# A change to a kernel

A Trainium2 kernel in Tile. Each change is traced through the code before it is run; then its result is given, and at the end why.

## The inputs

From the reference program:

~~~python
D_MODEL = 1024
BATCH = 1
SEQ = 1024
DEPTH = 2
DEC_BATCH = 1
DEC_SEQ = 64
PAST_LEN = 512
CHUNK = 64
N_MIXERS = 2
N_CONV_LAYERS = (DEPTH + 1) // 2
N_MLA_LAYERS = DEPTH // 2
CONV_WIDTH = 3
CONV_DIM = D_MODEL
N_HEADS = 16
QK_NOPE_DIM = 64
QK_ROPE_DIM = 32
V_HEAD_DIM = 64
QK_DIM = QK_NOPE_DIM + QK_ROPE_DIM
Q_LORA_RANK = 256
KV_LORA_RANK = 128
MLA_GATE_DIM = N_HEADS * V_HEAD_DIM
MLA_IN_DIM = Q_LORA_RANK + KV_LORA_RANK + QK_ROPE_DIM + MLA_GATE_DIM
ROPE_THETA = 10000.0
Q_BLOCK = 128
EPS = 1e-6
SM_SCALE = QK_DIM ** -0.5
NEG_INF = -1e30
kernel_name = "hybrid_shortconv_mla_stream_step"
_drawn_inputs = setup_inputs
def setup_inputs(seed: int = 0) -> dict:
    key = jax.random.key(seed)
    ks = jax.random.split(key, 20)
    f32 = jnp.float32
    def nrm(k, shape, scale):
        return jax.random.normal(k, shape, f32) * scale
    return {
        "x_prompt": nrm(ks[0], (BATCH, SEQ, D_MODEL), 1.0),
        "x_sample": nrm(ks[1], (DEC_BATCH, DEC_SEQ, D_MODEL), 1.0),
        "state_conv": nrm(ks[2], (N_CONV_LAYERS, DEC_BATCH, CONV_WIDTH - 1, CONV_DIM), 1.0),
        "cache_ckv": nrm(ks[3], (N_MLA_LAYERS, DEC_BATCH, PAST_LEN, KV_LORA_RANK), 1.0),
        "cache_krope": nrm(ks[4], (N_MLA_LAYERS, DEC_BATCH, PAST_LEN, QK_ROPE_DIM), 1.0),
        "norm_g": 1.0 + nrm(ks[5], (DEPTH, D_MODEL), 0.05),
        "final_norm_g": 1.0 + nrm(ks[6], (D_MODEL,), 0.05),
        "conv_w_in": nrm(ks[7], (N_CONV_LAYERS, D_MODEL, 4 * CONV_DIM), D_MODEL ** -0.5),
        "conv_w": nrm(ks[8], (N_CONV_LAYERS, CONV_WIDTH, CONV_DIM), CONV_WIDTH ** -0.5),
        "conv_w_out": nrm(ks[9], (N_CONV_LAYERS, CONV_DIM, D_MODEL), CONV_DIM ** -0.5),
        "mla_w_in": nrm(ks[10], (N_MLA_LAYERS, D_MODEL, MLA_IN_DIM), D_MODEL ** -0.5),
        "mla_q_norm_g": 1.0 + nrm(ks[11], (N_MLA_LAYERS, Q_LORA_RANK), 0.05),
        "mla_w_qb": nrm(ks[12], (N_MLA_LAYERS, Q_LORA_RANK, N_HEADS * QK_DIM), Q_LORA_RANK ** -0.5),
        "mla_kv_norm_g": 1.0 + nrm(ks[13], (N_MLA_LAYERS, KV_LORA_RANK), 0.05),
        "mla_w_kvb": nrm(ks[14], (N_MLA_LAYERS, KV_LORA_RANK, N_HEADS * (QK_NOPE_DIM + V_HEAD_DIM)), KV_LORA_RANK ** -0.5),
        "mla_w_out": nrm(ks[15], (N_MLA_LAYERS, MLA_GATE_DIM, D_MODEL), MLA_GATE_DIM ** -0.5),
    }
def setup_inputs(seed=0):
    import zlib
    import numpy as np
    out = dict(_drawn_inputs(seed))
    spreads = {}
    factors = {'cache_krope': 3.106, 'mla_q_norm_g': 8.0}
    for name, (base, spread) in spreads.items():
        noise = np.random.default_rng([zlib.crc32(name.encode()), seed]).standard_normal(out[name].shape)
        drawn = base * np.exp(spread * noise) if base else spread * noise
        out[name] = __import__('jax').numpy.asarray(drawn.astype(out[name].dtype))
    for name, factor in factors.items():
        out[name] = (out[name] * factor).astype(out[name].dtype)
    return out
~~~

## The kernel

This version passes the check below. Parts that the changes do not touch are left out, as marked.

~~~python
from contextlib import ExitStack
import numpy as np
import concourse.bass as bass
import concourse.tile as tile
from concourse import mybir
from concourse.masks import make_identity
from concourse._compat import with_exitstack
F32 = mybir.dt.float32
F32R = mybir.dt.float32r
I32 = mybir.dt.int32
AF = mybir.ActivationFunctionType
ALU = mybir.AluOpType
AX = mybir.AxisListType
PSUM = bass.MemoryType.PSUM
D = 1024
SEQ = 1024
DEC = 64
PAST = 512
T = SEQ + DEC
P = 128
KD = D // P
H = 16
NOPE, ROPE, VD = 64, 32, 64
QKD = NOPE + ROPE
QL, KVL = 256, 128
EPS = 1e-6
SM_SCALE = QKD ** -0.5
KEYS_S = PAST + DEC
CH = 64
NQT = SEQ // P
MASK_ROWS = SEQ // P
C_ST, C_CW, C_NG, C_FG, C_QG, C_KG = 0, 16, 40, 56, 64, 66
N_SMALL = 67
def r32(ap):
    return ap.bitcast(F32)
@with_exitstack
def kernel_body(ctx, tc, xT, small, w1, w2, w3, w3r, wpair, wqr, wv, wkT, w4,
# ... lines 38 to 40 left out
    V, A, G, PE, SP = nc.vector, nc.scalar, nc.gpsimd, nc.tensor, nc.sync
    x1_d = nc.dram_tensor("x1_scratch", (KD, P, T), F32, kind="Internal").ap()
    qr_d = nc.dram_tensor("qr_scratch", (2, H, ROPE, T), F32, kind="Internal").ap()
    const = ctx.enter_context(tc.tile_pool(name="const", bufs=1))
    pool_ps = [tc.alloc_tile_pool(name="ps_a", bufs=1, space=PSUM)]
    wp = [tc.alloc_tile_pool(name="wpool", bufs=1, side="right")]
    cnt = [0]
    def nm(s):
        cnt[0] += 1
        return f"{s}_{cnt[0]}"
    banks = {"g": 8}
    def gps(tag="g"):
        return pool_ps[0].tile([P, 512], F32, tag=tag, name=nm(tag), bufs=banks[tag])
    def sps():
        return pool_ps[0].tile([P, 1024], F32, tag="s", name=nm("s"), bufs=banks["s"])
    def new_psum(name, **tags):
        pool_ps[0].release()
        pool_ps[0] = tc.alloc_tile_pool(name=name, bufs=1, space=PSUM, reuse_waits="tile")
        banks.clear()
        banks.update(tags)
    sm = const.tile([P, N_SMALL + 2], F32, name="sm")
    SP.dma_start(out=sm[:, :N_SMALL], in_=small)
    ident = const.tile([P, P], F32, name="ident")
    make_identity(nc, ident)
    ones = const.tile([P, P], F32, name="ones")
    V.memset(ones, 1.0)
    gq = sm[:, N_SMALL:N_SMALL + 2]
    V.tensor_scalar_mul(gq, sm[:, C_QG:C_QG + 2], SM_SCALE)
    WN = [1024]
    def load_w(src, n, view=None, into=None, lo_engine=None):
        raw = wp[0].tile([P, WN[0]], F32, tag="wraw", name=nm("wraw"), bufs=3)
        if into is None:
            hi = wp[0].tile([P, WN[0]], F32R, tag="whi", name=nm("whi"), bufs=2)
            lo = wp[0].tile([P, WN[0]], F32R, tag="wlo", name=nm("wlo"), bufs=2)
        else:
            hi, lo = into
        dst = raw[:, :n] if view is None else view(raw[:, :n])
        SP.dma_start(out=dst, in_=src)
        A.copy(out=hi[:, :n], in_=raw[:, :n])
        (lo_engine or G).tensor_sub(lo[:, :n], raw[:, :n], r32(hi[:, :n]))
        return hi, lo
    def mm(ps, lhsT, rhs, start, stop):
        PE.matmul(ps, lhsT, rhs, start=start, stop=stop)
    def gemm(ps, wh, wl, xh, xl, nk):
        for k in range(nk):
            mm(ps, wh(k), xh(k), k == 0, False)
            mm(ps, wh(k), xl(k), False, False)
            mm(ps, wl(k), xh(k), False, k == nk - 1)
    def rstd(accs, out, n, width, tag="g"):
        offs = list(range(0, width - P, P)) + [width - P]
        nb = len(offs)
        p_ = gps(tag)
        for j, o in enumerate(offs):
            for i, acc in enumerate(accs):
                mm(p_[:, j:j + 1], acc[:, o:o + P], ones[:, 0:1], i == 0, i == len(accs) - 1)
        v, y, t = (const.tile([P, 9], F32, tag=k, name=nm(k), bufs=1)[:, :nb] for k in ("rsv", "rsy", "rst"))
        V.tensor_scalar(v, p_[:, :nb], 1.0 / n, EPS, op0=ALU.mult, op1=ALU.add)
        V.tensor_scalar(t.bitcast(I32), v.bitcast(I32), 1, None, op0=ALU.logical_shift_right)
        V.tensor_scalar(y.bitcast(I32), t.bitcast(I32), -1.0, float(0x5F3759DF), op0=ALU.mult, op1=ALU.add)
        for _ in range(3):
            V.tensor_mul(t, y, y)
            V.scalar_tensor_tensor(t, t, -0.5, v, op0=ALU.mult, op1=ALU.mult)
            V.scalar_tensor_tensor(y, t, 1.5, y, op0=ALU.add, op1=ALU.mult)
        return lambda: spread(y, offs, out, width, tag)
    def spread(y, offs, out, width, tag):
        nb = len(offs)
        for j0 in range(0, nb, 4):
            p_ = gps(tag)
            b0 = offs[j0]
            for j in range(j0, min(j0 + 4, nb)):
                dg = const.tile([P, P], F32, tag="dg", name=nm("dg"), bufs=2)
                V.tensor_scalar_mul(dg, ident, y[:, j:j + 1])
                o = offs[j] - b0
                mm(p_[:, o:o + P], ones, dg, True, True)
            b1 = min(b0 + 512, width)
            A.copy(out=out[:, b0:b1], in_=p_[:, :b1 - b0])
    CHK = [(0, 384), (384, 768), (768, T)]
    pX = tc.alloc_tile_pool(name="pX", bufs=1, side="right")
    XH = pX.tile([P, KD, T], F32R, name="XH")
    XL = pX.tile([P, KD, T], F32R, name="XL")
    p1 = tc.alloc_tile_pool(name="p1", bufs=1)
    YH = p1.tile([P, KD, T], F32R, name="YH")
    YL = p1.tile([P, KD, T], F32R, name="YL")
    rb = p1.tile([P, T], F32, name="rb")
    rb2 = p1.tile([P, T], F32, name="rb2")
    nconv = p1.tile([P, KD, 4], F32, name="nconv")
    def load_x(c):
        c0, c1 = CHK[c]
        n = c1 - c0
        for k in range(KD):
            s = p1.tile([P, 384], F32, tag="xst", name=nm("xst"), bufs=4)
# ... lines 132 to 137 left out
            else:
                q = p1.tile([P, 384], F32, tag="tA", name=nm("sq"), bufs=2)
                A.activation(out=q[:, :n], in_=s[:, :n], func=AF.Square)
                V.tensor_add(rb[:, c0:c1], rb[:, c0:c1], q[:, :n])
    def finish_x(c):
        c0, c1 = CHK[c]
        end = rstd([rb[:, c0:c1]], rb[:, c0:c1], D, c1 - c0)
        def rest():
            end()
            V.tensor_mul(rb2[:, c0:c1], rb[:, c0:c1], rb[:, c0:c1])
        return rest
    def conv_mm(c, W):
        c0, c1 = CHK[c]
        n = c1 - c0
        wh, wl = W
        ps_ = gps()
        gemm(ps_[:, :n],
             lambda k: wh[:, k * P:(k + 1) * P], lambda k: wl[:, k * P:(k + 1) * P],
             lambda k: XH[:, k, c0:c1], lambda k: XL[:, k, c0:c1], KD)
        return ps_
    def conv_evac(ct, u, zt, part, c, ps_):
        c0, c1 = CHK[c]
# ... lines 160 to 172 left out
        elif part == 3:
            z = p1.tile([P, 384], F32, tag="tZ", name=nm("z"), bufs=3)
# ... lines 175 to 178 left out
        else:
            z = zt[c]
            cv = p1.tile([P, 384], F32, tag="tC", name=nm("cv"), bufs=2)
# ... lines 182 to 192 left out
    PARTS = [1, 2, 3, 0]
    for ct in range(KD):
        u = p1.tile([P, SEQ + DEC + 4], F32, tag="u", name=nm("u"), bufs=2)
# ... lines 196 to 198 left out
        if ct == 0:
            W = {}
# ... lines 201 to 217 left out
        else:
            for part in PARTS:
                W = load_w(w1[ct][part], 1024)
                for c in range(3):
                    conv_evac(ct, u, zt, part, c, conv_mm(c, W))
    SP.dma_start(out=o_conv, in_=nconv.rearrange("p a b -> p (a b)"))
    acc1 = const.tile([P, T], F32, name="acc1")
    for dt in range(KD):
        wh, wl = load_w(w2[dt], 1024)
        xr = p1.tile([P, T + 4], F32, tag="u", name=nm("xr"), bufs=2)
        SP.dma_start(out=xr[:, :T], in_=xT[dt])
        g = sm[:, C_NG + 8 + dt:C_NG + 9 + dt]
        for c, (c0, c1) in enumerate(CHK):
# ... lines 231 to 240 left out
            else:
                q = p1.tile([P, 384], F32, tag="tA", name=nm("sq"), bufs=2)
                A.activation(out=q[:, :n], in_=xr[:, c0:c1], func=AF.Square)
                V.tensor_add(acc1[:, c0:c1], acc1[:, c0:c1], q[:, :n])
        SP.dma_start(out=x1_d[dt], in_=xr[:, :T])
    p1.release()
    new_psum("ps_b", z=2, g=2, s=2)
    ZQ, ZS = 1, (1, 1, 2, 1, 1, 1)
    pz = tc.alloc_tile_pool(name="pz", bufs=1, reuse_waits="tile")
    SZ = pz.tile([P, KD, T], F32, name="SZ")
    pq = tc.alloc_tile_pool(name="pq", bufs=1, reuse_waits="tile")
    QNH = pq.tile([P, 2, SEQ], F32R, name="QNH")
    QNL = pq.tile([P, 2, SEQ], F32R, name="QNL")
    CKH = pq.tile([P, SEQ], F32R, name="CKH")
    CKL = pq.tile([P, SEQ], F32R, name="CKL")
    KR = pq.tile([P, SEQ], F32R, name="KR")
    KR64 = slice(64, 96)
    p3 = tc.alloc_tile_pool(name="p3", bufs=1, reuse_waits="tile")
    QNS = p3.tile([P, 2, 2, DEC], F32R, name="QNS")
    CSH = p3.tile([P, KEYS_S], F32R, name="CSH")
    CSL = p3.tile([P, KEYS_S], F32R, name="CSL")
    CNH = p3.tile([P, 5, P], F32R, name="CNH")
    CNL = p3.tile([P, 5, P], F32R, name="CNL")
    KSR = p3.tile([96, KEYS_S], F32R, name="KSR")
    QSR = p3.tile([96, H, DEC], F32R, name="QSR")
    p3t = tc.alloc_tile_pool(name="p3t", bufs=1, reuse_waits="tile")
# ... lines 267 to 270 left out
    SP.dma_start(out=cosb, in_=cosT)
    SP.dma_start(out=sinb, in_=sinT)
    SHUF = [(i + 16) % 32 for i in range(32)]
    r1 = acc1
    def xg(ps, wh, wl, c0, c1):
        gemm(ps, lambda k: wh[:, k * P:(k + 1) * P], lambda k: wl[:, k * P:(k + 1) * P],
             lambda k: XH[:, k, c0:c1], lambda k: XL[:, k, c0:c1], KD)
    def split(hi, lo, src):
        A.copy(out=hi, in_=src)
        V.tensor_sub(lo, src, r32(hi))
    def z_stream():
        W = {0: load_w(w3[3], 1024)}
# ... lines 283 to 298 left out
    def Z(n):
        for _ in range(n):
            next(zs, None)
    end = rstd([acc1], r1, D, T)
    lat = {}
    def latent_mm(f, c):
        c0, c1 = CHK[c]
        if c == 0:
            lat[f] = load_w(w3[f], 1024)
        ps = gps("z")[:, :c1 - c0]
        xg(ps, *lat[f], c0, c1)
        return ps
    def latent_evac(f, c, ps):
        c0, c1 = CHK[c]
        V.tensor_mul(ql[f][:, c0:c1], ps, r1[:, c0:c1])
    held = [latent_mm(0, 0), latent_mm(0, 1)]
# ... lines 315 to 321 left out
    bq = p3t.tile([P, T], F32, name="bq")
    A.activation(out=aq, in_=ql[0], func=AF.Square)
    A.activation(out=bq, in_=ql[1], func=AF.Square)
    latent_evac(2, 0, latent_mm(2, 0))
    end = rstd([aq, bq], aq, QL, T)
# ... lines 327 to 332 left out
    A.activation(out=bq, in_=ql[2], func=AF.Square)
    wr = wp[0].tile([P, 1024], F32, tag="wraw", name="wr_raw", bufs=3)
    SP.dma_start(out=wr[:, :KD * ROPE], in_=w3r)
    wrs = wp[0].tile([P, 1024], F32R, tag="whi", name="wrs", bufs=2)
# ... lines 337 to 339 left out
    for c, (c0, c1) in enumerate(CHK):
        n = c1 - c0
        ps = gps("z")
# ... lines 343 to 345 left out
        t1 = p3t.tile([P, 512], F32, tag="qt1", name=nm("kt1"), bufs=2)[:ROPE]
        t2 = p3t.tile([P, 512], F32, tag="qt2", name=nm("kt2"), bufs=2)[:ROPE]
        A.copy(out=t1[:, :n], in_=ps[ROPE:2 * ROPE, :n])
# ... lines 349 to 357 left out
    end = rstd([bq], bq, KVL, T)
    SP.dma_start(out=o_kr, in_=kr)
    split(KR[0:32, :], KR[32:64, :], kr[:, :SEQ])
    def q_rope(g, c):
        c0, c1 = [(0, 512), (512, 1024), (1024, T)][c]
        n = c1 - c0
        if c != 1:
            raw = wp[0].tile([P, 1024], F32, tag="wraw", name=nm("wraw"), bufs=3)
            wh = p3t.tile([P, 256], F32R, tag="wqh", name=nm("wqh"), bufs=2)
            wl = p3t.tile([P, 256], F32R, tag="wql", name=nm("wql"), bufs=2)
# ... lines 368 to 370 left out
        wh, wl = lat["q"]
        ps = gps()
# ... lines 373 to 377 left out
        t1 = p3t.tile([P, 512], F32, tag="qt1", name=nm("qt1"), bufs=2)
        t2 = p3t.tile([P, 512], F32, tag="qt2", name=nm("qt2"), bufs=2)
# ... lines 380 to 383 left out
        qh = p3t.tile([P, 512], F32R, tag="qrh", name=nm("qrh"), bufs=2)
        qlo = p3t.tile([P, 512], F32R, tag="qrl", name=nm("qrl"), bufs=1)
        A.copy(out=qh[:, :n], in_=t1[:, :n])
# ... lines 387 to 392 left out
    for s, rows in ((0, slice(0, 32)), (1, slice(32, 64)), (0, slice(64, 96))):
        SP.dma_start(out=r32(QSR[rows]), in_=qr_d[s, :, :, SEQ:].rearrange("h r t -> r h t"))
# ... lines 395 to 397 left out
    SP.dma_start(out=o_ckv, in_=ql[2])
    SP.dma_start(out=kall[:, :PAST], in_=kropeT)
    V.tensor_copy(kall[:, PAST:], kr[:, SEQ:])
    A.copy(out=KSR[0:32, :], in_=kall)
    A.copy(out=KSR[32:64, :], in_=kall)
    V.tensor_sub(KSR[64:96, :], kall, r32(KSR[32:64, :]))
    craw = wp[0].tile([P, 1024], F32, tag="wraw", name="craw", bufs=3)
    SP.dma_start(out=craw[:, :PAST], in_=cacheT)
    SP.dma_start(out=craw[:, PAST:], in_=cacheN)
    A.copy(out=CSH[:, :PAST], in_=craw[:, :PAST])
    G.tensor_sub(CSL[:, :PAST], craw[:, :PAST], r32(CSH[:, :PAST]))
    cn3 = craw[:, PAST:].rearrange("p (j f) -> p j f", f=P)
    A.copy(out=CNH[:, 0:4, :], in_=cn3)
# ... lines 411 to 416 left out
    ps = gps()
    PE.transpose(out=ps[:DEC, :P], in_=ql[2][:, SEQ:], identity=ident)
    split(CNH[:DEC, 4, :], CNL[:DEC, 4, :], ps[:DEC, :P])
    p3t.release()
    pS = tc.alloc_tile_pool(name="pS", bufs=1, reuse_waits="tile")
    def softmax(S3, n, Pt, rows=P):
        st = const.tile([P, 4], F32, tag="st", name=nm("st"), bufs=4)
        V.tensor_reduce(out=st[:, 0:1], in_=S3, axis=AX.XY, op=ALU.max, negate=True)
        A.activation(out=Pt, in_=S3, func=AF.Exp, bias=st[:, 0:1], accum_out=st[:, 1:2])
        V.reciprocal(st[:, 2:3], st[:, 1:2])
        G.tensor_scalar(Pt, Pt, st[:, 2:3], 1.0, op0=ALU.mult, op1=ALU.mult)
    PSH = pS.tile([P, 5, 2 * P], F32R, name="PSH")
    PSL = pS.tile([P, 5, 2 * P], F32R, name="PSL")
    os_ = const.tile([P, 8, DEC], F32, name="os_")
    def add_halves(out, ps3):
        A.copy(out=out, in_=ps3[:, :, 1, :])
        V.tensor_add(out, ps3[:, :, 0, :], out)
    def sample_q(half):
        wh, wl = load_w(wpair[4 * half:4 * half + 4, :, 0:256].rearrange("h p f -> p h f"), 1024,
                        lambda t: t.rearrange("p (h f) -> p h f", f=256))
        ps = gps()
# ... lines 438 to 443 left out
        t = pS.tile([P, 4, DEC], F32, tag="qt", name=nm("qst"))
        add_halves(t, ps.rearrange("p (j a t) -> p j a t", a=2, t=DEC))
        QS = pS.tile([P, 4, 2, DEC], F32R, tag="QS", name=nm("QS"))
        split(QS[:, :, 0, :], QS[:, :, 1, :], t)
        return QS
    def sample_quarter(qd, QS):
        raw = wp[0].tile([P, 1024], F32, tag="wraw", name=nm("wraw"), bufs=3)
        wsh = pS.tile([P, 2, 256], F32R, tag="wsh", name=nm("wsh"))
        wsl = pS.tile([P, 2, 256], F32R, tag="wsl", name=nm("wsl"))
        raw = raw[:, :512].rearrange("p (a f) -> p a f", a=2)
        for a, src in enumerate((wkT, wv)):
            SP.dma_start(out=raw[:, a, :], in_=src[:, qd * 256:(qd + 1) * 256])
        A.copy(out=wsh, in_=raw)
# ... lines 457 to 467 left out
        t = pS.tile([P, 4, DEC], F32, tag="qt", name=nm("qat"))
# ... lines 469 to 471 left out
        QAH = pS.tile([P, 4, DEC], F32R, tag="qh", name=nm("QAH"))
        QAL = pS.tile([P, 4, DEC], F32R, tag="ql", name=nm("QAL"))
# ... lines 474 to 477 left out
        for g in range(2):
            S = sps()
# ... lines 480 to 489 left out
            Pt = pS.tile([P, KEYS_S], F32, tag="Ps", name=nm("Ps"), bufs=2)
# ... lines 491 to 493 left out
        for g in range(2):
# ... lines 495 to 499 left out
            tp = gps()
            PE.transpose(out=tp[:DEC, :P], in_=Pt[:, PAST:], identity=ident)
            split(PSH[:DEC, 4, g * P:(g + 1) * P], PSL[:DEC, 4, g * P:(g + 1) * P], tp[:DEC, :P])
            Z(ZS[3 + g])
        ps = gps()
        for j in range(5):
            r = slice(0, P if j < 4 else DEC)
            mm(ps[:, :256], CNH[r, j, :], PSH[r, j, :], j == 0, False)
            mm(ps[:, :256], CNH[r, j, :], PSL[r, j, :], False, False)
            mm(ps[:, :256], CNL[r, j, :], PSH[r, j, :], False, j == 4)
        OLH = pS.tile([P, 2 * P], F32R, tag="qh", name=nm("OLH"))
        OLL = pS.tile([P, 2 * P], F32R, tag="ql", name=nm("OLL"))
        split(OLH, OLL, ps[:, :256])
        Z(ZS[5])
        ps = gps()
        for j in range(2):
            o = ps[:, j * P:(j + 1) * P]
            mm(o, wvh[:, j * P:(j + 1) * P], OLH[:, j * P:(j + 1) * P], True, False)
            mm(o, wvh[:, j * P:(j + 1) * P], OLL[:, j * P:(j + 1) * P], False, False)
            mm(o, wvl[:, j * P:(j + 1) * P], OLH[:, j * P:(j + 1) * P], False, True)
        p4 = ps[:, :256].rearrange("p (j a t) -> p j a t", a=2, t=DEC)
        for a in range(2):
            rows = slice(64 * a, 64 * a + 64)
            A.copy(out=os_[rows, 2 * qd:2 * qd + 2, :], in_=p4[rows, :, a, :])
    for qd in range(4):
        if qd % 2 == 0:
            QS = sample_q(qd // 2)
        sample_quarter(qd, QS)
    pS.release()
    p3.release()
    NQ = 3
    QB, KB = {}, {}
    pk = tc.alloc_tile_pool(name="pk", bufs=1, reuse_waits="tile")
    for i in (0, 1):
        KB[i] = pk.tile([P, 2, SEQ], F32R, name=f"KB{i}")
        QB[i] = pk.tile([P, 2, SEQ], F32R, name=f"QB{i}")
    MR = slice(96, 96 + MASK_ROWS)
    def fixed_rows(i):
        mst = pk.tile([P, 2, 512], F32R, tag="stg", name=nm("mst"), bufs=2)
        m2 = r32(mst).rearrange("p a b -> p (a b)")
        SP.dma_start(out=m2[0:MASK_ROWS], in_=qmask)
        SP.dma_start(out=m2[32:32 + MASK_ROWS], in_=kmask)
        V.tensor_copy(QB[i][MR, 0, :], m2[0:MASK_ROWS])
        V.tensor_copy(KB[i][MR, 0, :], m2[32:32 + MASK_ROWS])
        V.tensor_copy(KB[i][KR64, 0, :], r32(KR[0:32, :]))
        V.tensor_copy(KB[i][KR64, 1, :], r32(KR[32:64, :]))
    for i in (0, 1):
        fixed_rows(i)
    def gen_qk(hp):
        wh, wl = load_w(wpair[hp], 384)
        for j in range(2):
            h = 2 * hp + j
            for s in range(2):
                SP.dma_start(out=r32(QB[h % NQ][KR64, s, :]), in_=qr_d[s, h, :, :SEQ])
        def step(kind, c):
            cs = slice(c * 512, (c + 1) * 512)
            ps = gps()
            if kind == "k":
                gemm(ps, lambda k: wh[:, 256:384], lambda k: wl[:, 256:384],
                     lambda k: CKH[:, cs], lambda k: CKL[:, cs], 1)
            else:
                gemm(ps, lambda k: wh[:, k * P:(k + 1) * P], lambda k: wl[:, k * P:(k + 1) * P],
                     lambda k: QNH[:, k, cs], lambda k: QNL[:, k, cs], 2)
            stg = pk.tile([P, 2, 512], F32R, tag="stg", name=nm("stg"), bufs=2)
            split(stg[:, 0, :], stg[:, 1, :], ps)
            for j in range(2):
                dst = (KB if kind == "k" else QB)[(2 * hp + j) % NQ]
                SP.dma_start(out=r32(dst[0:64, :, cs]), in_=r32(stg[64 * j:64 * j + 64]))
        return [lambda kind=kind, c=c: step(kind, c) for c in range(2) for kind in "kq"]
    for f in gen_qk(0):
        f()
        Z(2)
    Z(99)
    for f in range(KD):
        A.activation(out=SZ[:, f, :], in_=SZ[:, f, :], func=AF.Silu)
        G.tensor_mul(SZ[:, f, SEQ:], SZ[:, f, SEQ:], os_[:, f, :])
    new_psum("ps_c", g=4, s=2)
    pX.release()
    wp[0].release()
    WN[0] = 384
    wp[0] = tc.alloc_tile_pool(name="wpool2", bufs=1, side="right", reuse_waits="tile")
    pk2 = tc.alloc_tile_pool(name="pk2", bufs=1, side="right", reuse_waits="tile")
    KB[2] = pk2.tile([P, 2, SEQ], F32R, name="KB2")
    QB[2] = pk2.tile([P, 2, SEQ], F32R, name="QB2")
    fixed_rows(2)
    pa = tc.alloc_tile_pool(name="pa", bufs=1, reuse_waits="tile")
    def gen_v(qd):
        VB = [pa.tile([P, NQT, 2, P], F32R, tag="VB", name=nm("VB"), bufs=3) for _ in range(2)]
        wh, wl = load_w(wv[:, qd * 256:(qd + 1) * 256], 256)
        def step(j2):
            ps = gps()
            for jj in range(2):
                j = 2 * j2 + jj
                o = ps[:, jj * 256:(jj + 1) * 256]
                ks = slice(j * P, (j + 1) * P)
                mm(o, CKH[:, ks], wh[:, :256], True, False)
                mm(o, CKH[:, ks], wl[:, :256], False, False)
                mm(o, CKL[:, ks], wh[:, :256], False, True)
            src = ps.rearrange("p (j h v) -> p j h v", j=2, v=VD)
            for a in range(2):
                vb = VB[a][:, 2 * j2:2 * j2 + 2]
                split(vb[:, :, :, 0:VD], vb[:, :, :, VD:P], src[:, :, 2 * a:2 * a + 2, :])
        return VB, [lambda j2=j2: step(j2) for j2 in range(NQT // 2)]
    VBS = {}
    def front(h, i):
        qb, kb = QB[h % NQ], KB[h % NQ]
        n = P * (i + 1)
        if n <= 512:
            nb, w, S = 1, n, gps()
        else:
            nb, w, S = 2, n // 2, sps()
        qs = slice(i * P, (i + 1) * P)
        for b in range(nb):
            o = S[:, b * 512:b * 512 + w]
            ks = slice(b * w, (b + 1) * w)
            mm(o, qb[0:104, 0, qs], kb[0:104, 0, ks], True, False)
            mm(o, qb[0:96, 0, qs], kb[0:96, 1, ks], False, False)
            mm(o, qb[0:96, 1, qs], kb[0:96, 0, ks], False, True)
        if nb == 1:
            Pt = pa.tile([P, 512], F32, tag="Ph", name=nm("Ph"), bufs=2)
            S3 = S[:, None, :w]
        else:
            Pt = pa.tile([P, SEQ], F32, tag="Pt", name=nm("Pt"), bufs=2)
            S3 = S.rearrange("p (b n) -> p b n", b=2)[:, :, :w]
        softmax(S3, w, Pt[:, :n])
        return Pt
    PP = {}
    def back(h, i, Pt):
        pr, sub = i // 2, i % 2
        if (h, pr) not in PP:
            t, nb = PTAG[pr]
            PP[h, pr] = [pa.tile([P, nb, 256], F32R, tag=x + t, name=nm(x), bufs=1) for x in ("PH", "PL")]
            last = False
        else:
            last = True
        PH, PL = PP[h, pr]
        for j0 in range(0, i + 1, 4):
            m = min(4, i + 1 - j0)
            tp = gps()
            for j in range(m):
                PE.transpose(out=tp[:, j * P:(j + 1) * P], in_=Pt[:, (j0 + j) * P:(j0 + j + 1) * P], identity=ident)
            split(PH[:, j0:j0 + m, sub * P:(sub + 1) * P], PL[:, j0:j0 + m, sub * P:(sub + 1) * P],
                  tp[:, :m * P].rearrange("p (j q) -> p j q", q=P))
        return (lambda: pv(h, pr)) if last else None
    def pv(h, pr):
        PH, PL = PP[h, pr]
        nj = 2 * pr + 2
        hp = h // 2
        vb = VBS[h // 4][hp % 2]
        ps = gps()
        for j in range(nj):
            c0 = P if j == nj - 1 else 0
            lhsT = vb[:, j, h % 2, :]
            mm(ps[:, c0:256], lhsT, PH[:, j, c0:], j == 0, False)
            mm(ps[:, c0:256], lhsT, PL[:, j, c0:], False, j == nj - 1)
        ot = pa.tile([P, 256], F32, tag="ot", name=nm("ot"), bufs=2)
        ol = pa.tile([P, 256], F32, tag="ol", name=nm("ol"), bufs=2)
        rows = slice(64 * (h % 2), 64 * (h % 2) + 64)
        A.copy(out=ol[0:64], in_=ps[64:128, :256])
        V.tensor_add(ot[rows], ps[0:64, :256], ol[0:64])
        cs = slice(pr * 256, (pr + 1) * 256)
        G.tensor_mul(SZ[rows, hp, cs], SZ[rows, hp, cs], ot[rows])
    ORDER = [0, 6, 1, 7, 4, 2, 5, 3]
    SKEW, PVD = 3, 1
    PTAG = {0: ("a", 6), 2: ("a", 6), 1: ("b", 8), 3: ("b", 8)}
    steps = [(h, i) for h in range(H) for i in ORDER]
    VBS[0], todo = gen_v(0)
    pend, late = [], []
    for n, (h, i) in enumerate(steps):
        if n % 8 == 0:
            if h % 2 and h + 1 < H:
                todo += gen_qk((h + 1) // 2)
            if h % 4 == 2 and h + 2 < H:
                VBS[h // 4 + 1], st = gen_v(h // 4 + 1)
                todo += st
        pend.append((h, i, front(h, i)))
        if len(pend) > SKEW:
            late.append(back(*pend.pop(0)))
            if len(late) > PVD:
                f = late.pop(0)
                if f:
                    f()
        if todo:
            todo.pop(0)()
    for p_ in pend:
        late.append(back(*p_))
    for f in late:
        if f:
            f()
    pa.release()
    pk.release()
    pq.release()
    pk2.release()
    wp[0].release()
    new_psum("ps_d", g=8)
    WN[0] = 1024
    wp[0] = tc.alloc_tile_pool(name="wpool3", bufs=1, side="right", reuse_waits="tile")
    pr_ = tc.alloc_tile_pool(name="po_r", bufs=1, side="right", reuse_waits="tile")
    po = tc.alloc_tile_pool(name="po", bufs=1, reuse_waits="tile")
    GRP = [[(0, 416), (416, 832)], [(832, T)]]
    OS = {}
    for grp in GRP:
        for c0, c1 in grp:
            for k in range(KD):
                pool = pr_ if c0 == 0 else po
                oh = pool.tile([P, c1 - c0], F32R, name=f"OH{c0}_{k}")
                ol = pool.tile([P, c1 - c0], F32R, name=f"OL{c0}_{k}")
                split(oh, ol, SZ[:, k, c0:c1])
                OS[c0, k] = oh, ol
    X2 = po.tile([P, KD, 832], F32, name="X2")
    fins = []
    def finish(x2, c0, c1, a0, sq):
        n = c1 - c0
        rf = po.tile([P, 416], F32, tag="rf", name=nm("rf"), bufs=2)
        end = rstd([acc1[:, c0:c1], sq], rf[:, :n], D, n)
        yield
        yield
        end()
        for dt in range(KD):
            (G if dt % 3 == 2 and c1 == T else V).tensor_mul(x2[:, dt, a0:a0 + n], x2[:, dt, a0:a0 + n], rf[:, :n])
            (A if dt % 2 and c1 == T else SP).dma_start(out=o_y[dt][:, c0:c1], in_=x2[:, dt, a0:a0 + n])
            if dt == 3:
                yield
    def advance():
        if fins and next(fins[0], 0) == 0:
            fins.pop(0)
    for gi, grp in enumerate(GRP):
        b0, b1 = grp[0][0], grp[-1][1]
        x2 = X2 if gi == 0 else po.tile([P, KD, 256], F32, name="X2b")
        for dt in range(KD):
            wh, wl = load_w(w4[dt], 1024, lo_engine=V if gi and dt % 2 else G)
            x1 = po.tile([P, 832], F32, tag="x1", name=nm("x1"), bufs=2)
            SP.dma_start(out=x1[:, :b1 - b0], in_=x1_d[dt][:, b0:b1])
            for c0, c1 in grp:
                n = c1 - c0
                a0, a1 = c0 - b0, c1 - b0
                ps = gps()
                gemm(ps[:, :n],
                     lambda k: wh[:, k * P:(k + 1) * P], lambda k: wl[:, k * P:(k + 1) * P],
                     lambda k: OS[c0, k][0], lambda k: OS[c0, k][1], KD)
                xs = x2[:, dt, a0:a1]
                V.tensor_add(xs, ps[:, :n], x1[:, a0:a1])
                if dt == 0:
                    A.activation(out=acc1[:, c0:c1], in_=xs, func=AF.Square)
                else:
                    q = po.tile([P, 416], F32, tag="sq", name=nm("sq"), bufs=3)
                    A.activation(out=q[:, :n], in_=xs, func=AF.Square)
                    if dt < KD - 1:
                        V.tensor_add(acc1[:, c0:c1], acc1[:, c0:c1], q[:, :n])
                    else:
                        fins.append(finish(x2, c0, c1, a0, q[:, :n]))
                A.activation(out=xs, in_=xs, func=AF.Copy, scale=sm[:, C_FG + dt:C_FG + dt + 1])
            advance()
    while fins:
        advance()
    po.release()
    pr_.release()
    wp[0].release()
    pz.release()
    pool_ps[0].release()
_OUTS = [((KD, P, T), "float32"), ((P, KD * 4), "float32"), ((P, T), "float32"), ((ROPE, T), "float32")]
def _tiles(w, nf):
    k, f = w.shape
    return np.ascontiguousarray(w.reshape(k // P, P, f // nf, nf).transpose(2, 1, 0, 3)).reshape(f // nf, P, (k // P) * nf)
def _constants():
    inv = (1.0 / (10000.0 ** (np.arange(0, ROPE, 2, dtype=np.float32) / np.float32(ROPE)))).astype(np.float32)
    pos = np.concatenate([np.arange(SEQ), PAST + np.arange(DEC)]).astype(np.float32)
    ang = pos[:, None] * inv[None, :]
    cos, sin = np.cos(ang).astype(np.float32).T, np.sin(ang).astype(np.float32).T
    cosT = np.tile(np.concatenate([cos, cos], 0), (4, 1))
    sinT = np.tile(np.concatenate([-sin, sin], 0), (4, 1))
    chunk = np.arange(SEQ) // CH
    rows = np.arange(MASK_ROWS)[:, None]
    qmask = np.where(chunk[None, :] == 2 * rows, -1e30, 0.0).astype(np.float32)
    kmask = np.where(chunk[None, :] == 2 * rows + 1, 1.0, 0.0).astype(np.float32)
    return np.ascontiguousarray(cosT), np.ascontiguousarray(sinT), qmask, kmask
def kernel(**inputs):
# ... lines 777 to 788 left out
    ], axis=0)
# ... lines 790 to 799 left out
    wpair = np.concatenate([wqn, wk], axis=2)
    wqr = wqb[..., NOPE:].reshape(2, P, 4, P).transpose(1, 2, 0, 3).reshape(P, 1024)
    wv = wkvb[..., NOPE:].reshape(P, 1024)
# ... lines 803 to 812 left out
    arrays, args = {}, []
    for name, v in ins.items():
        v = np.ascontiguousarray(v)
        arrays[f"in_{name}"] = v
        args.append(nc.dram_tensor(f"in_{name}", v.shape, mybir.dt.from_np(v.dtype), kind="ExternalInput").ap())
    for i, (shape, dtype) in enumerate(_OUTS):
        args.append(nc.dram_tensor(f"out_{i}", shape, mybir.dt.from_np(np.dtype(dtype)), kind="ExternalOutput").ap())
# ... lines 820 to 833 left out
~~~

## The check

Each version is built for the chip and then run in the instruction-level simulator with its race detector on. The run must end, and the outputs must be finite and agree with the reference within bounds. A version can fail by a data race, a semaphore race, a deadlock, NaN or inf, wrong values, a read of memory that it has not written, or a refusal by the build. The simulator fills memory that was never written with NaN and refuses most reads of bytes that still belong to an earlier tile. Tile gives a tile its slot at its first write; tiles of one tag take their slots in the order in which the code first writes them, while other ready work may be reordered; a deadlock over slots is found when the kernel is built. The race detector takes semaphore waits and drains, with what follows from them, as order. Queue order serves between TensorE's matmuls and transposes, except in the row-tile case below; on another engine it does not order a compute instruction's write after an earlier compute instruction's read, whatever the distance. It also counts as data races, when nothing orders them, two engines on one PSUM bank and 32-partition quadrant, reads included; two matmuls from different row tiles of one tiling mode into one bank and quadrant; and two Pool instructions in which different Q7 cores both read or both write the same 16 partitions, the cores being counted from each operand's start partition. A wait on an engine's compute instruction covers its earlier compute instructions. Most reads of SBUF or PSUM bytes last written under another tensor's name are refused, padding included.

## Change 1, to the kernel above

~~~diff
--- before.py
+++ after.py
@@ -1,3 +1,4 @@
+import heapq
 from contextlib import ExitStack
 import numpy as np
 import concourse.bass as bass
@@ -33,6 +34,149 @@
 N_SMALL = 67
 def r32(ap):
     return ap.bitcast(F32)
+PLAN = dict(even=[7, 0, 6, 1, 4, 2, 3, 5], odd=[2, 1, 0, 6, 3, 4, 7, 5], last=[1, 5, 3, 4, 7, 0, 2, 6], T=1.9, PV=1.1,
+            qk0=-0.7, qks=2.0, v0=6.7, vs=1.2, v00=4.0)
+def _halves(i):
+    n = P * (i + 1)
+    return (1, n) if n <= 512 else (2, n // 2)
+def _attention_steps(plan):
+    steps = []
+    def add(name, eng, ns, deps, rank, take=(), free=()):
+        steps.append((name, eng, ns, deps, take, free, rank))
+    rank = {(h, i): 8 * h + k for h in range(H)
+            for k, i in enumerate(plan["last" if h == H - 1 else "odd" if h % 2 else "even"])}
+    groups = {i: [(j, min(4, i + 1 - j)) for j in range(0, i + 1, 4)] for i in range(NQT)}
+    for qd in range(4):
+        b = 8 * (4 * qd - 2) + plan["v0"] if qd else plan["v00"]
+        key = ("v", qd)
+        done = [("PV", h, pr) for h in (4 * qd - 4, 4 * qd - 3) for pr in range(4)] if qd else []
+        add(("WD", key), "DMA", 2500, done[:1], b - 8)
+        add(("WH", key), "A", 307, [("WD", key)], b - 2 if qd else -9, ["w"])
+        add(("WL", key), "G", 687, [("WH", key)], b - 2 if qd else -9)
+        for j2 in range(4):
+            r = b + j2 * plan["vs"]
+            add(("VV", qd, j2), "PE", 654, [("WL", key)] + done, r, [1], ["w"] if j2 == 3 else [])
+            for a in range(2):
+                add(("VH", qd, j2, a), "A", 264, [("VV", qd, j2)], r)
+                add(("VL", qd, j2, a), "V", 335, [("VH", qd, j2, a)], r, [], [("VV", qd, j2)] if a else [])
+    for hp in range(1, H // 2):
+        b = 8 * (2 * hp - 1) + plan["qk0"]
+        key = ("qk", hp)
+        past = [("S", 2 * hp - 2, i) for i in range(NQT)]
+        add(("WD", key), "DMA", 2500, past[:1], b - 8)
+        add(("WH", key), "A", 413, [("WD", key)], b - 2, ["w"])
+        add(("WL", key), "G", 956, [("WH", key)], b - 2)
+        add(("QR", hp), "DMA", 3000, past, b)
+        for q, kc in enumerate([("k", 0), ("q", 0), ("k", 1), ("q", 1)]):
+            r = b + q * plan["qks"]
+            k = (hp,) + kc
+            add(("QK",) + k, "PE", 1290 if kc[0] == "q" else 645, [("WL", key)], r, [1], ["w"] if q == 3 else [])
+            add(("QH",) + k, "A", 478, [("QK",) + k], r, ["stg"])
+            add(("QL",) + k, "V", 602, [("QH",) + k], r, [], [("QK",) + k])
+            add(("QP",) + k, "DMA", 2500, [("QL",) + k] + past, r, [], ["stg"])
+    for (h, i), r in rank.items():
+        n = P * (i + 1)
+        nb, w = _halves(i)
+        hi = (h, i)
+        big = nb == 2
+        need = [("QP", h // 2) + kc for kc in (("k", 0), ("q", 0), ("k", 1), ("q", 1))] + [("QR", h // 2)] if h > 1 else []
+        add(("S",) + hi, "PE", 3 * nb * (max(53, w / 2.4) + 2), need, r, [nb])
+        add(("M",) + hi, "V", 65 + n / 0.96, [("S",) + hi], r)
+        add(("E",) + hi, "A", 238 + n / 1.2, [("M",) + hi], r, ["Pt" if big else "Ph"], [("S",) + hi])
+        add(("R",) + hi, "V", 75, [("E",) + hi], r)
+        add(("N",) + hi, "G", 244 + n / 1.2, [("R",) + hi], r)
+        pr = i // 2
+        first, tag = r < rank[h, i ^ 1], "P" + str(pr % 2)
+        for j, m in groups[i]:
+            g = (h, i, j, m)
+            last = j == groups[i][-1][0]
+            add(("T",) + g, "PE", 109 * m, [("N",) + hi], r + plan["T"], [1], ["Pt" if big else "Ph"] if last else [])
+            add(("H",) + g, "A", 51 + P * m / 1.2, [("T",) + g], r + plan["T"], [tag] if first and j == 0 else [])
+            add(("L",) + g, "V", 69 + P * m / 0.96, [("H",) + g], r + plan["T"], [], [("T",) + g])
+        if not first:
+            nj = 2 * pr + 2
+            p = (h, pr)
+            need = [("L", h, x) + g for x in (i, i ^ 1) for g in groups[x]]
+            need += [("VL", h // 4, j2, h // 2 % 2) for j2 in range(4)]
+            add(("PV",) + p, "PE", 107 * nj + 80 * nj - 107, need, r + plan["PV"], [1], [tag])
+            add(("OC",) + p, "A", 264, [("PV",) + p], r + plan["PV"], ["o"])
+            add(("OA",) + p, "V", 335, [("OC",) + p], r + plan["PV"], [], [("PV",) + p])
+            add(("OG",) + p, "G", 687, [("OA",) + p], r + plan["PV"], [], ["o"])
+    return steps
+def _attention_plan(plan=PLAN, times=None):
+    steps = {s[0]: s for s in _attention_steps(plan)}
+    banks, owned = [0, 0, 0, 0], {}
+    free = dict(Pt=2, Ph=2, P0=1, P1=1, stg=2, w=2, o=2)
+    after, left, ready_at = {n: [] for n in steps}, {}, {}
+    for n, s in steps.items():
+        left[n], ready_at[n] = len(s[3]), 0.0
+        for d in s[3]:
+            after[d].append(n)
+    queue = {e: [] for e in ("PE", "V", "A", "G", "DMA")}
+    busy = dict.fromkeys(queue, 0.0)
+    busy["A"] = 3000.0
+    order, freed, serial = [], [], {n: k for k, n in enumerate(steps)}
+    wake = [0.0]
+    def bank(size):
+        for state in (1, 2, 0) if size == 1 else (0,):
+            if state in banks:
+                return 2 * banks.index(state) + (state == 1)
+    def takes(n):
+        return all(bank(b) is not None if isinstance(b, int) else free[b] for b in steps[n][4])
+    def enqueue(n):
+        heapq.heappush(queue[steps[n][1]], (steps[n][6], serial[n], n))
+        heapq.heappush(wake, ready_at[n])
+    for n in steps:
+        if left[n] == 0:
+            enqueue(n)
+    while wake:
+        t = heapq.heappop(wake)
+        while freed and freed[0][0] <= t:
+            b = heapq.heappop(freed)[2]
+            if b in owned:
+                i, size = owned[b]
+                banks[i // 2] &= ~(3 if size == 2 else 1 << i % 2)
+            else:
+                free[b] += 1
+        for e, q in queue.items():
+            if busy[e] > t:
+                continue
+            held = []
+            while q:
+                item = heapq.heappop(q)
+                n = item[2]
+                _, _, ns, _, take, give, _ = steps[n]
+                if ready_at[n] > t or not takes(n):
+                    held.append(item)
+                    continue
+                for b in take:
+                    if isinstance(b, int):
+                        i = bank(b)
+                        owned[n] = i, b
+                        banks[i // 2] |= 3 if b == 2 else 1 << i % 2
+                    else:
+                        free[b] -= 1
+                order.append(n)
+                if times is not None:
+                    times[n] = t
+                end = t + ns
+                heapq.heappush(wake, end)
+                for b in give:
+                    heapq.heappush(freed, (end + 150, len(order), b))
+                    heapq.heappush(wake, end + 150)
+                for m in after[n]:
+                    lag = 0 if steps[m][1] == e else 200 if e == "PE" else 140
+                    ready_at[m] = max(ready_at[m], end + lag)
+                    left[m] -= 1
+                    if left[m] == 0:
+                        enqueue(m)
+                if e != "DMA":
+                    busy[e] = end
+                    break
+            for item in held:
+                heapq.heappush(q, item)
+    assert len(order) == len(steps)
+    return order, {n: i for n, (i, size) in owned.items()}
 @with_exitstack
 def kernel_body(ctx, tc, xT, small, w1, w2, w3, w3r, wpair, wqr, wv, wkT, w4,
                        cacheT, cacheN, kropeT, cosT, sinT, qmask, kmask,
@@ -573,119 +717,168 @@
     for f in range(KD):
         A.activation(out=SZ[:, f, :], in_=SZ[:, f, :], func=AF.Silu)
         G.tensor_mul(SZ[:, f, SEQ:], SZ[:, f, SEQ:], os_[:, f, :])
-    new_psum("ps_c", g=4, s=2)
+    new_psum("ps_c")
+    PS = [pool_ps[0].tile([P, 1024], F32, name=f"PS{i}") for i in range(4)]
     pX.release()
     wp[0].release()
-    WN[0] = 384
     wp[0] = tc.alloc_tile_pool(name="wpool2", bufs=1, side="right", reuse_waits="tile")
     pk2 = tc.alloc_tile_pool(name="pk2", bufs=1, side="right", reuse_waits="tile")
     KB[2] = pk2.tile([P, 2, SEQ], F32R, name="KB2")
     QB[2] = pk2.tile([P, 2, SEQ], F32R, name="QB2")
     fixed_rows(2)
     pa = tc.alloc_tile_pool(name="pa", bufs=1, reuse_waits="tile")
-    def gen_v(qd):
-        VB = [pa.tile([P, NQT, 2, P], F32R, tag="VB", name=nm("VB"), bufs=3) for _ in range(2)]
-        wh, wl = load_w(wv[:, qd * 256:(qd + 1) * 256], 256)
-        def step(j2):
-            ps = gps()
-            for jj in range(2):
-                j = 2 * j2 + jj
-                o = ps[:, jj * 256:(jj + 1) * 256]
-                ks = slice(j * P, (j + 1) * P)
-                mm(o, CKH[:, ks], wh[:, :256], True, False)
-                mm(o, CKH[:, ks], wl[:, :256], False, False)
-                mm(o, CKL[:, ks], wh[:, :256], False, True)
-            src = ps.rearrange("p (j h v) -> p j h v", j=2, v=VD)
-            for a in range(2):
-                vb = VB[a][:, 2 * j2:2 * j2 + 2]
-                split(vb[:, :, :, 0:VD], vb[:, :, :, VD:P], src[:, :, 2 * a:2 * a + 2, :])
-        return VB, [lambda j2=j2: step(j2) for j2 in range(NQT // 2)]
-    VBS = {}
-    def front(h, i):
+    order, banks_of = _attention_plan()
+    def bank(*name):
+        i = banks_of[name]
+        return PS[i // 2], PS[i // 2][:, i % 2 * 512:i % 2 * 512 + 512]
+    PTAG = {0: ("a", 6), 2: ("a", 6), 1: ("b", 8), 3: ("b", 8)}
+    pin = tc.keep_in_program_order
+    TL = {}
+    def pmm(ps, lhsT, rhs, start, stop):
+        pin(PE.matmul(ps, lhsT, rhs, start=start, stop=stop))
+    def a_scores(h, i):
         qb, kb = QB[h % NQ], KB[h % NQ]
-        n = P * (i + 1)
-        if n <= 512:
-            nb, w, S = 1, n, gps()
-        else:
-            nb, w, S = 2, n // 2, sps()
+        nb, w = _halves(i)
+        S = bank("S", h, i)[nb == 1]
         qs = slice(i * P, (i + 1) * P)
         for b in range(nb):
             o = S[:, b * 512:b * 512 + w]
             ks = slice(b * w, (b + 1) * w)
-            mm(o, qb[0:104, 0, qs], kb[0:104, 0, ks], True, False)
-            mm(o, qb[0:96, 0, qs], kb[0:96, 1, ks], False, False)
-            mm(o, qb[0:96, 1, qs], kb[0:96, 0, ks], False, True)
-        if nb == 1:
+            pmm(o, qb[0:104, 0, qs], kb[0:104, 0, ks], True, False)
+            pmm(o, qb[0:96, 0, qs], kb[0:96, 1, ks], False, False)
+            pmm(o, qb[0:96, 1, qs], kb[0:96, 0, ks], False, True)
+        TL["S", h, i] = S.rearrange("p (b n) -> p b n", b=nb)[:, :, :w]
+    def a_max(h, i):
+        TL["st", h, i] = st = const.tile([P, 4], F32, tag="st8", name=nm("st"), bufs=8)
+        pin(V.tensor_reduce(out=st[:, 0:1], in_=TL["S", h, i], axis=AX.XY, op=ALU.max, negate=True))
+    def a_exp(h, i):
+        st = TL["st", h, i]
+        if i < 4:
             Pt = pa.tile([P, 512], F32, tag="Ph", name=nm("Ph"), bufs=2)
-            S3 = S[:, None, :w]
         else:
             Pt = pa.tile([P, SEQ], F32, tag="Pt", name=nm("Pt"), bufs=2)
-            S3 = S.rearrange("p (b n) -> p b n", b=2)[:, :, :w]
-        softmax(S3, w, Pt[:, :n])
-        return Pt
-    PP = {}
-    def back(h, i, Pt):
-        pr, sub = i // 2, i % 2
-        if (h, pr) not in PP:
-            t, nb = PTAG[pr]
-            PP[h, pr] = [pa.tile([P, nb, 256], F32R, tag=x + t, name=nm(x), bufs=1) for x in ("PH", "PL")]
-            last = False
-        else:
-            last = True
-        PH, PL = PP[h, pr]
-        for j0 in range(0, i + 1, 4):
-            m = min(4, i + 1 - j0)
-            tp = gps()
-            for j in range(m):
-                PE.transpose(out=tp[:, j * P:(j + 1) * P], in_=Pt[:, (j0 + j) * P:(j0 + j + 1) * P], identity=ident)
-            split(PH[:, j0:j0 + m, sub * P:(sub + 1) * P], PL[:, j0:j0 + m, sub * P:(sub + 1) * P],
-                  tp[:, :m * P].rearrange("p (j q) -> p j q", q=P))
-        return (lambda: pv(h, pr)) if last else None
-    def pv(h, pr):
-        PH, PL = PP[h, pr]
+        TL["P", h, i] = Pt = Pt[:, :P * (i + 1)]
+        pin(A.activation(out=Pt, in_=TL.pop(("S", h, i)), func=AF.Exp, bias=st[:, 0:1], accum_out=st[:, 1:2]))
+    def a_recip(h, i):
+        st = TL["st", h, i]
+        pin(V.reciprocal(st[:, 2:3], st[:, 1:2]))
+    def a_norm(h, i):
+        Pt, st = TL["P", h, i], TL.pop(("st", h, i))
+        pin(G.tensor_scalar(Pt, Pt, st[:, 2:3], 1.0, op0=ALU.mult, op1=ALU.mult))
+    def a_transpose(h, i, j0, m):
+        TL["T", h, i, j0] = tp = bank("T", h, i, j0, m)[1]
+        for j in range(m):
+            pin(PE.transpose(out=tp[:, j * P:(j + 1) * P], in_=TL["P", h, i][:, (j0 + j) * P:(j0 + j + 1) * P],
+                             identity=ident))
+    def a_parts(h, i, j0, m):
+        k, sub = ("PV", h, i // 2), i % 2
+        if k not in TL:
+            t, nb = PTAG[i // 2]
+            TL[k] = [pa.tile([P, nb, 256], F32R, tag=x + t, name=nm(x), bufs=1) for x in ("PH", "PL")]
+        return [x[:, j0:j0 + m, sub * P:(sub + 1) * P] for x in TL[k]] + [
+            TL["T", h, i, j0][:, :m * P].rearrange("p (j q) -> p j q", q=P)]
+    def a_hi(*a):
+        hi, lo, src = a_parts(*a)
+        pin(A.copy(out=hi, in_=src))
+    def a_lo(*a):
+        hi, lo, src = a_parts(*a)
+        pin(V.tensor_sub(lo, src, r32(hi)))
+    def a_pv(h, pr):
+        PH, PL = TL.pop(("PV", h, pr))
         nj = 2 * pr + 2
-        hp = h // 2
-        vb = VBS[h // 4][hp % 2]
-        ps = gps()
+        vb = TL["VB", h // 4][h // 2 % 2]
+        TL["O", h, pr] = ps = bank("PV", h, pr)[1]
         for j in range(nj):
             c0 = P if j == nj - 1 else 0
-            lhsT = vb[:, j, h % 2, :]
-            mm(ps[:, c0:256], lhsT, PH[:, j, c0:], j == 0, False)
-            mm(ps[:, c0:256], lhsT, PL[:, j, c0:], False, j == nj - 1)
-        ot = pa.tile([P, 256], F32, tag="ot", name=nm("ot"), bufs=2)
-        ol = pa.tile([P, 256], F32, tag="ol", name=nm("ol"), bufs=2)
+            pmm(ps[:, c0:256], vb[:, j, h % 2, :], PH[:, j, c0:], j == 0, False)
+        for j in range(nj):
+            c0 = P if j == nj - 1 else 0
+            half = slice(64 * (j % 2), 64 * (j % 2) + 64)
+            pmm(ps[half, c0:256], vb[:, j, h % 2, 0:VD], PL[:, j, c0:], False, j >= nj - 2)
+    def a_out_copy(h, pr):
+        TL["ol", h, pr] = ol = pa.tile([P, 256], F32, tag="ol", name=nm("ol"), bufs=2)
+        pin(A.copy(out=ol[0:64], in_=TL["O", h, pr][64:128, :256]))
+    def a_out_add(h, pr):
         rows = slice(64 * (h % 2), 64 * (h % 2) + 64)
-        A.copy(out=ol[0:64], in_=ps[64:128, :256])
-        V.tensor_add(ot[rows], ps[0:64, :256], ol[0:64])
-        cs = slice(pr * 256, (pr + 1) * 256)
-        G.tensor_mul(SZ[rows, hp, cs], SZ[rows, hp, cs], ot[rows])
-    ORDER = [0, 6, 1, 7, 4, 2, 5, 3]
-    SKEW, PVD = 3, 1
-    PTAG = {0: ("a", 6), 2: ("a", 6), 1: ("b", 8), 3: ("b", 8)}
-    steps = [(h, i) for h in range(H) for i in ORDER]
-    VBS[0], todo = gen_v(0)
-    pend, late = [], []
-    for n, (h, i) in enumerate(steps):
-        if n % 8 == 0:
-            if h % 2 and h + 1 < H:
-                todo += gen_qk((h + 1) // 2)
-            if h % 4 == 2 and h + 2 < H:
-                VBS[h // 4 + 1], st = gen_v(h // 4 + 1)
-                todo += st
-        pend.append((h, i, front(h, i)))
-        if len(pend) > SKEW:
-            late.append(back(*pend.pop(0)))
-            if len(late) > PVD:
-                f = late.pop(0)
-                if f:
-                    f()
-        if todo:
-            todo.pop(0)()
-    for p_ in pend:
-        late.append(back(*p_))
-    for f in late:
-        if f:
-            f()
+        TL["ot", h, pr] = ot = pa.tile([P, 256], F32, tag="ot", name=nm("ot"), bufs=2)
+        pin(V.tensor_add(ot[rows], TL.pop(("O", h, pr))[0:64, :256], TL.pop(("ol", h, pr))[0:64]))
+    def a_gate(h, pr):
+        rows = slice(64 * (h % 2), 64 * (h % 2) + 64)
+        sz = SZ[rows, h // 2, pr * 256:(pr + 1) * 256]
+        pin(G.tensor_mul(sz, sz, TL.pop(("ot", h, pr))[rows]))
+    def a_w_load(key, src, n):
+        TL["raw", key] = raw = wp[0].tile([P, 384], F32, tag="wraw", name=nm("wraw"), bufs=3)
+        SP.dma_start(out=raw[:, :n], in_=src)
+    def a_w_hi(key, n):
+        TL["w", key] = [wp[0].tile([P, 384], F32R, tag=x, name=nm(x), bufs=2) for x in ("whi", "wlo")]
+        pin(A.copy(out=TL["w", key][0][:, :n], in_=TL["raw", key][:, :n]))
+    def a_w_lo(key, n):
+        hi, lo = TL["w", key]
+        pin(G.tensor_sub(lo[:, :n], TL.pop(("raw", key))[:, :n], r32(hi[:, :n])))
+    def a_rope_rows(hp):
+        for h in (2 * hp, 2 * hp + 1):
+            for s in range(2):
+                SP.dma_start(out=r32(QB[h % NQ][KR64, s, :]), in_=qr_d[s, h, :, :SEQ])
+    def a_qk(hp, kind, c):
+        wh, wl = TL["w", ("qk", hp)]
+        cs = slice(c * 512, (c + 1) * 512)
+        TL["qk", hp, kind, c] = ps = bank("QK", hp, kind, c)[1]
+        if kind == "k":
+            trip = [(wh[:, 256:384], CKH[:, cs]), (wl[:, 256:384], CKH[:, cs]), (wh[:, 256:384], CKL[:, cs])]
+        else:
+            trip = []
+            for k in range(2):
+                ws = slice(k * P, (k + 1) * P)
+                trip += [(wh[:, ws], QNH[:, k, cs]), (wl[:, ws], QNH[:, k, cs]), (wh[:, ws], QNL[:, k, cs])]
+        for n_, (lhsT, rhs) in enumerate(trip):
+            pmm(ps, lhsT, rhs, n_ == 0, n_ == len(trip) - 1)
+    def a_qk_hi(*k):
+        TL["stg", k] = stg = pk.tile([P, 2, 512], F32R, tag="stg", name=nm("stg"), bufs=2)
+        pin(A.copy(out=stg[:, 0, :], in_=TL[("qk",) + k]))
+    def a_qk_lo(*k):
+        stg = TL["stg", k]
+        pin(V.tensor_sub(stg[:, 1, :], TL.pop(("qk",) + k), r32(stg[:, 0, :])))
+    def a_qk_place(hp, kind, c):
+        stg = TL.pop(("stg", (hp, kind, c)))
+        for j in range(2):
+            dst = (KB if kind == "k" else QB)[(2 * hp + j) % NQ]
+            SP.dma_start(out=r32(dst[0:64, :, c * 512:(c + 1) * 512]), in_=r32(stg[64 * j:64 * j + 64]))
+    def a_v(qd, j2):
+        wh, wl = TL["w", ("v", qd)]
+        TL["v", qd, j2] = ps = bank("VV", qd, j2)[1]
+        for jj in range(2):
+            j = 2 * j2 + jj
+            o = ps[:, jj * 256:(jj + 1) * 256]
+            ks = slice(j * P, (j + 1) * P)
+            pmm(o, CKH[:, ks], wh[:, :256], True, False)
+            pmm(o, CKH[:, ks], wl[:, :256], False, False)
+            pmm(o, CKL[:, ks], wh[:, :256], False, True)
+    def v_parts(qd, j2, a):
+        if ("VB", qd) not in TL:
+            TL["VB", qd] = [None, None]
+        if TL["VB", qd][a] is None:
+            TL["VB", qd][a] = pa.tile([P, NQT, 2, P], F32R, tag="VB", name=nm("VB"), bufs=3)
+        vb = TL["VB", qd][a][:, 2 * j2:2 * j2 + 2]
+        src = TL["v", qd, j2].rearrange("p (j h v) -> p j h v", j=2, v=VD)
+        return vb[:, :, :, 0:VD], vb[:, :, :, VD:P], src[:, :, 2 * a:2 * a + 2, :]
+    def a_v_hi(*k):
+        hi, lo, src = v_parts(*k)
+        pin(A.copy(out=hi, in_=src))
+    def a_v_lo(*k):
+        hi, lo, src = v_parts(*k)
+        pin(V.tensor_sub(lo, src, r32(hi)))
+    act = dict(S=a_scores, M=a_max, E=a_exp, R=a_recip, N=a_norm, T=a_transpose, H=a_hi, L=a_lo,
+               PV=a_pv, OC=a_out_copy, OA=a_out_add, OG=a_gate,
+               WD=a_w_load, WH=a_w_hi, WL=a_w_lo, QR=a_rope_rows, QK=a_qk, QH=a_qk_hi, QL=a_qk_lo, QP=a_qk_place,
+               VV=a_v, VH=a_v_hi, VL=a_v_lo)
+    for name in order:
+        kind, args = name[0], name[1:]
+        if kind == "WD":
+            key = args[0]
+            args = (key, wpair[key[1]], 384) if key[0] == "qk" else (key, wv[:, key[1] * 256:(key[1] + 1) * 256], 256)
+        elif kind in ("WH", "WL"):
+            args = (args[0], 384 if args[0][0] == "qk" else 256)
+        act[kind](*args)
     pa.release()
     pk.release()
     pq.release()
~~~

### Trace

1. The diff, in order.
 - `import heapq`, `PLAN`, `_halves`, `_attention_steps` and `_attention_plan` run in Python and compute an emission order and PSUM bank numbers.
 - `new_psum("ps_c")` holds four `PS{i}` tiles `[P, 1024]`. `WN[0] = 384` is gone.
 - `gen_v`, `front`, `back` and `pv` and the step loop become `a_*` functions. Nearly every compute instruction goes through `pin = tc.keep_in_program_order`.
 - Statistics tag `st8` has 8 slots. `Ph`, `Pt`, `ot`, `ol`, `stg`, `whi`, `wlo` have 2, `wraw` and `VB` 3. `PHa`, `PLa`, `PHb`, `PLb` have 1.
 - `a_pv` places the low-part products in alternating 64-partition halves.
 - The final loop emits `act[kind](*args)` in plan order.

2. PSUM space. Four tiles of 1024 fp32 are 4 KiB per partition each, so 2 banks each and 8 in all. Bank `i` is half `i % 2` of `PS[i // 2]`, 512 columns, exactly one bank. Score tiles with `nb == 2` take a whole pair. No `gps()` call falls between this hunk and `new_psum("ps_d", g=8)`, so the empty `banks` map is never consulted. Explicit names keep the four tiles on separate slots, as with `KB{i}`.

3. `WN`. `load_w` is not called in the attention phase; `a_w_load` and `a_w_hi` use width 384 directly. `WN[0] = 1024` follows before the next `load_w`. Closed.

4. `a_pv` arithmetic. Does the half-wise sum stay right? The first loop, with `j == 0` as start over columns 0:256, writes Vhi·PH in rows 0:64 and Vlo·PH in rows 64:128. The second adds Vhi·PL to rows 0:64 for even `j` and 64:128 for odd `j`. `a_out_add` adds the halves, so each product is counted once; only Vlo·PL is dropped, which is second order. The output start partitions 0 and 64 are column tiles; K is 128, so there is one row tile. The Trainium skill's PSUM page lets column tiles share a bank on disjoint partitions and makes the row-tile case the dangerous one. The accumulate bits were set by the first loop. The last `j` reads columns P:256 only, which the odd block wrote. Closed.

5. K/Q buffers. Can `QP` of pair hp be emitted before scores of head 2hp-3, which shares `h % 3`? `past` lists only head 2hp-2. Scores of one size class leave the PE heap by rank, and head 2hp-3 is ready earlier and has lower ranks, so all its scores precede the last ones of head 2hp-2. Closed.

6. `stg`, `ot`, `ol`, `Ph`, `Pt`. Each is taken in the plan at its first write and given back when its last reader is planned, so the emitted order places the last reader before the next owner. `ot` and `ol` share `o`, taken at `OC` and given at `OG`. `VB` has three slots: qd 1 takes the third and then that of `VB[0][0]`, whose readers (heads 0 and 1) are in `done`. Closed.

7. `PH`/`PL`, one slot per tag. The plan's guard is `[tag] if first and j == 0 else []` on `H`. So only the first block's group at `j == 0` waits for the tag; the `j == 4` group and both groups of the partner block wait only for their transpose. The kernel creates the pair in `a_parts` at whichever `H` of the pair is emitted first: `if k not in TL: ... pa.tile(... bufs=1)`. Can an unguarded `H` be emitted while the slot belongs to another pair?

8. Even heads, `[7, 0, 6, 1, 4, 2, 3, 5]`. Tag b: blocks 7,6 (pr 3), then 2,3 (pr 1). Tag a: 0,1 (pr 0), then 4,5 (pr 2). The pairs on one tag do not interleave, so the earlier pair's copies normally precede.

9. Odd heads, `[2, 1, 0, 6, 3, 4, 7, 5]`. Tag b: block 2 opens pr 1, then block 6 opens pr 3 before block 3 closes pr 1. `H(h,6,0,4)` is held for P1, which returns only with `PV(h,1)`, which needs block 3's copy. `H(h,6,4,3)` takes nothing. Counting from the end of `N(6)`: transposes 436 and 327 ns after a 140 lag end near 903, so that copy is ready near 1103. `N(3)` takes about 671 ns behind `N(6)`; its transpose starts near 903, ends near 1339, and its copy is ready near 1539. The lower rank also wins on A. A shortage of a two-bank pair could let block 3 overtake, so this is very likely rather than proved for each head.

10. Last head, `[1, 5, 3, 4, 7, 0, 2, 6]`. Tag a: block 1 opens pr 0; block 5 (rank +1) opens pr 2; block 0, which closes pr 0, has rank +5. `H(15,5,0,4)` is held for P0. `H(15,5,4,2)`, `H(15,4,0,4)` and `H(15,4,4,1)` are unguarded. For block 0 to come first, its copy would have to pass those of blocks 5 and 4, which have lower ranks on every engine. Nothing printed makes that happen.

11. What the emitted order means for slots. Take `H(15,5,4,2)` before `H(15,0,0,1)` on A. It creates the pr 2 tile in tag `PHa`, `bufs=1`, and its first write needs the slot of pr 0. That slot is freed after `PV(15,0)`, which reads columns written by `H(15,0,0,1)`. Both copies are `pin(A.copy(...))`, so program order on ScalarE puts `H(15,0,0,1)` after `H(15,5,4,2)`. The cycle is: copy 5 waits for the release, the release for the PV, the PV for copy 0, and copy 0 stands behind copy 5. The Trainium skill's TensorE page calls the ScalarE queue strict FIFO, so nothing breaks the cycle at run time either. The cycle in step 9 is the same with 6 and 3 on `PHb`.

12. Does the planner itself notice? Its copy of the last block 0 needs no tag, so `PV(15,0)` gets planned, P0 returns, the held copy goes, and `assert len(order) == len(steps)` is met. The model does not see that the unguarded copy already claimed the slot.

13. `st8`. Eight slots are not modelled by the plan. Pre-exponent blocks are bounded by banks and later ones by four `Ph`/`Pt` tiles, so more than eight live is conceivable but unlikely. This stays a lesser risk of the same kind.

14. Weighing. The arithmetic, banks and K/Q reuse close. The interleaved pairs on one-slot tags, with a guard on one of several copies and a pinned ScalarE order, form a wait cycle, all but unavoidable in head 15 and likely already in head 1. A slot cycle is found at the build, before any data is computed. The forecast is a deadlock.

Verdict before the run: it deadlocks (chance of passing: 14 in 100).

### Result

The version deadlocked.

~~~text
DeadlockException: Deadlock detected!
Tile PH_740_6476 (needed by I-6478, InstTensorCopy from kernel.py::782) is waiting for a slot of tag 'PHa' of pool 'pa' (bufs=1); all of that tag's slots are held by PH_731_6416.
Tile wraw_888_7489 (needed by I-7490, InstDMACopy from kernel.py::811) is waiting for a slot of tag 'wraw' of pool 'wpool2' (bufs=3); all of that tag's slots are held by wraw_749_6553, wraw_787_6779, wraw_862_7315.
If the tiles on a line above must be live at the same time, raise bufs= for their tag or give some of them another tag.
  line 1013, in kernel: with tile.TileContext(nc) as tc:
~~~

## Why change 1 failed

Another version passed the same check. Against the failing version (the hunks that bear on the fault; 7 others are left out):

~~~diff
--- before.py
+++ after.py
@@ -91,14 +91,16 @@
             g = (h, i, j, m)
             last = j == groups[i][-1][0]
             add(("T",) + g, "PE", 109 * m, [("N",) + hi], r + plan["T"], [1], ["Pt" if big else "Ph"] if last else [])
-            add(("H",) + g, "A", 51 + P * m / 1.2, [("T",) + g], r + plan["T"], [tag] if first and j == 0 else [])
+            x = i if first else i ^ 1
+            need = [("T",) + g] + [("H", h, x) + groups[x][0]] * (j > 0 or not first)
+            add(("H",) + g, "A", 51 + P * m / 1.2, need, r + plan["T"], [tag] if first and j == 0 else [])
             add(("L",) + g, "V", 69 + P * m / 0.96, [("H",) + g], r + plan["T"], [], [("T",) + g])
         if not first:
             nj = 2 * pr + 2
             p = (h, pr)
             need = [("L", h, x) + g for x in (i, i ^ 1) for g in groups[x]]
             need += [("VL", h // 4, j2, h // 2 % 2) for j2 in range(4)]
-            add(("PV",) + p, "PE", 107 * nj + 80 * nj - 107, need, r + plan["PV"], [1], [tag])
+            add(("PV",) + p, "PE", 214 * nj - 107, need, r + plan["PV"], [1], [tag])
             add(("OC",) + p, "A", 264, [("PV",) + p], r + plan["PV"], ["o"])
             add(("OA",) + p, "V", 335, [("OC",) + p], r + plan["PV"], [], [("PV",) + p])
             add(("OG",) + p, "G", 687, [("OA",) + p], r + plan["PV"], [], ["o"])
~~~

The message says a `PHa` tile, needed by an `InstTensorCopy`, waits for the tag's one slot, held by another `PHa` tile. Tag a carries pairs 0 and 2 (`PTAG`), and `a_parts` creates a pair's tiles at whichever copy of the pair is emitted first. The planner charges the tag to one copy only: `[tag] if first and j == 0 else []` on `H`. The other copies of a pair (the `j == 4` group and the whole partner block) wait only for their transpose. So the plan may emit such a copy while the slot still belongs to the other pair. The copies are pinned on ScalarE, so nothing that stands behind such a copy there can run; if the older pair's `PV` still needs some of it, a copy of that pair or of V, that `PV` cannot run and the slot is never released. Head 15 (`[1, 5, 3, 4, 7, 0, 2, 6]`) opens pair 2 before block 0 closes pair 0, and it is the only head that interleaves the pairs of tag a. It is not the one in the message: four `wraw` tiles are numbered after `PH_740`, while head 15's scores wait, through `QP`, for the last `qk` load, and by then too few loads are left. An earlier head jams, where pair 2 only follows pair 0; there the `j == 4` copy of block 4, emitted while its `j == 0` copy is held for the tag, is the likely one.

The `wraw` line is likely downstream: its three holders wait for pinned work behind the stuck copy.

The repair's `need` makes every other copy depend on the first block's first `H`, the one that takes the tag. That cures the planner's model, not just the message. The rule is in the code (`bufs=1`, pinned order) and the message.

On a chip. The build stops while the instructions are being ordered, so no program exists and nothing reaches a chip.

The trace in hindsight. Steps 7, 11 and 12 decided it: the guard on one copy, and a pinned copy that claims the slot early. The result settles that `PHa` jams in a head before 15, so the message shows neither step 10's head 15 nor step 9's `PHb`, and step 14 put the jam in the wrong place. Step 8 was wrong to rest on copies that do not interleave: the slot is freed by the older pair's `PV`, not by its copies, and the `j == 4` copy of block 4 can be emitted before that.

Step 4 holds: for even and odd `j` alike the second loop multiplies `vb[:, j, h % 2, 0:VD]`, which is Vhi, so only Vlo·PL is dropped.

Step 10's rank argument is a simulation by hand, not run.

To carry over. When a precomputed emission order is pinned and a tag has one slot, check that every instruction able to create the tile first, not just the usual one, is guarded by the slot in the planner.
